# A change to a kernel

A Trainium2 kernel in Tile. Each change is traced through the code before it is run; then its result is given, and at the end why.

## The inputs

From the reference program:

~~~python
D_MODEL = 2048
BATCH = 1
SEQ = 256
DEPTH = 1
MEM_LEN = 256
CONV_WIDTH = 1024
CONV_K = 31
SSM_WIDTH = 1024
SSM_GROUP = 16
SSM_GROUPS = SSM_WIDTH // SSM_GROUP
SSM_STATE = 64
XA_HEADS = 4
XA_HEAD_DIM = D_MODEL // XA_HEADS
D_FF = 5632
FFN_K = 3
EPS = 1e-6
DT_MIN = 1e-3
DT_MAX = 1e-1
IN_COLS = 2 * CONV_WIDTH + SSM_WIDTH + 2 * D_MODEL
kernel_name = "griffin_gated_conformer_s5_hybrid"
_drawn_inputs = setup_inputs
def setup_inputs(seed: int = 0) -> dict:
    key = jax.random.key(seed)
    ks = iter(jax.random.split(key, 40))
    def nrm(shape, scale):
        return jax.random.normal(next(ks), shape, jnp.float32) * scale
    def gain(shape):
        return 1.0 + nrm(shape, 0.02)
    L = DEPTH
    n = jnp.arange(SSM_STATE, dtype=jnp.float32)
    a_re = -0.5 + nrm((L, SSM_GROUPS, SSM_STATE), 0.01)
    a_im = math.pi * n[None, None, :] + nrm((L, SSM_GROUPS, SSM_STATE), 0.01)
    log_dt = jax.random.uniform(next(ks), (L, SSM_GROUPS), jnp.float32,
                                math.log(DT_MIN), math.log(DT_MAX))
    return {
        "x": nrm((BATCH, SEQ, D_MODEL), 1.0),
        "mem": nrm((BATCH, MEM_LEN, D_MODEL), 1.0),
        "mix_norm_g": gain((L, D_MODEL)),
        "w_in": nrm((L, D_MODEL, IN_COLS), D_MODEL ** -0.5),
        "conv_dw_w": nrm((L, CONV_K, CONV_WIDTH), CONV_K ** -0.5),
        "conv_dw_b": nrm((L, CONV_WIDTH), 0.02),
        "conv_ln_g": gain((L, CONV_WIDTH)),
        "conv_ln_b": nrm((L, CONV_WIDTH), 0.02),
        "conv_w_pw": nrm((L, CONV_WIDTH, D_MODEL), CONV_WIDTH ** -0.5),
        "ssm_a_re": a_re,
        "ssm_a_im": a_im,
        "ssm_log_dt": log_dt,
        "ssm_b_re": nrm((L, SSM_GROUPS, SSM_STATE, SSM_GROUP), (2 * SSM_GROUP) ** -0.5),
        "ssm_b_im": nrm((L, SSM_GROUPS, SSM_STATE, SSM_GROUP), (2 * SSM_GROUP) ** -0.5),
        "ssm_c_re": nrm((L, SSM_GROUPS, SSM_GROUP, SSM_STATE), SSM_STATE ** -0.5),
        "ssm_c_im": nrm((L, SSM_GROUPS, SSM_GROUP, SSM_STATE), SSM_STATE ** -0.5),
        "ssm_d": nrm((L, SSM_WIDTH), 1.0),
        "ssm_w_glu": nrm((L, SSM_WIDTH, 2 * D_MODEL), SSM_WIDTH ** -0.5),
        "w_out": nrm((L, D_MODEL, D_MODEL), D_MODEL ** -0.5),
        "xa_norm_g": gain((L, D_MODEL)),
        "mem_norm_g": gain((L, D_MODEL)),
        "xa_w_q": nrm((L, D_MODEL, D_MODEL), D_MODEL ** -0.5),
        "xa_w_kv": nrm((L, D_MODEL, 2 * D_MODEL), D_MODEL ** -0.5),
        "xa_w_o": nrm((L, D_MODEL, D_MODEL), D_MODEL ** -0.5),
        "ffn_norm_g": gain((L, D_MODEL)),
        "ffn_w_up": nrm((L, D_MODEL, 2 * D_FF), D_MODEL ** -0.5),
        "ffn_dw_w": nrm((L, FFN_K, 2 * D_FF), FFN_K ** -0.5),
        "ffn_w_down": nrm((L, D_FF, D_MODEL), D_FF ** -0.5),
        "final_norm_g": gain((D_MODEL,)),
    }
def setup_inputs(seed=0):
    import zlib
    import numpy as np
    out = dict(_drawn_inputs(seed))
    spreads = {}
    factors = {'mix_norm_g': 5.92,
     'conv_dw_b': 4.057,
     'conv_ln_g': 6.924,
     'conv_ln_b': 8.0,
     'ssm_a_re': 8.0,
     'ssm_a_im': 3.495,
     'ssm_log_dt': 3.572,
     'ssm_b_re': 4.967,
     'ssm_b_im': 4.943,
     'ssm_c_re': 4.972,
     'ssm_c_im': 4.917,
     'xa_norm_g': 8.0,
     'mem_norm_g': 8.0,
     'ffn_norm_g': 3.976,
     'final_norm_g': 2.733}
    for name, (base, spread) in spreads.items():
        noise = np.random.default_rng([zlib.crc32(name.encode()), seed]).standard_normal(out[name].shape)
        drawn = base * np.exp(spread * noise) if base else spread * noise
        out[name] = __import__('jax').numpy.asarray(drawn.astype(out[name].dtype))
    for name, factor in factors.items():
        out[name] = (out[name] * factor).astype(out[name].dtype)
    return out
~~~

## The kernel

This version passes the check below.

~~~python
import math
from contextlib import ExitStack
import concourse.bass as bass
import concourse.tile as tile
from concourse import mybir
from concourse._compat import with_exitstack
F32 = mybir.dt.float32
F32R = mybir.dt.float32r
AF = mybir.ActivationFunctionType
ALU = mybir.AluOpType
AX = mybir.AxisListType
PSUM = bass.MemoryType.PSUM
DRAM = bass.MemoryType.DRAM
D = 2048
T = 256
EPS = 1e-6
MAGIC = 12582912.0
TWO_PI = 6.2831850
C1 = 6.28125
C2 = 0.0019353071795864769
PAIRS = (range(0, 6), range(6, 11))
XSCALE = 1.0 / math.sqrt(512.0)
PC = {}
_o = 0
for _n, _w in (("mix_g", 16), ("xa_g", 16), ("mem_g", 16), ("ffn_g", 16), ("fin_g", 16),
               ("cdw", 248), ("cdb", 8), ("lng", 8), ("lnb", 8), ("sd", 8),
               ("a_re", 32), ("a_im", 32), ("ldt", 32), ("fdw", 264)):
    PC[_n] = (_o, _o + _w)
    _o += _w
PCOLS = _o
CCOLS = 128 + 128 + 64
class Body:
    AHEAD = 2
    RAW = 3
    ROOM = 1.5
    def __init__(self, ctx, tc, i, out):
        self.ctx, self.tc, self.i, self.out = ctx, tc, i, out
        nc = self.nc = tc.nc
        self.const = ctx.enter_context(tc.tile_pool(name="const", bufs=1))
        self.wp = ctx.enter_context(tc.tile_pool(name="wp", bufs=1))
        self.xa = ctx.enter_context(tc.tile_pool(name="xa", bufs=1))
        self.sp = ctx.enter_context(tc.tile_pool(name="sp", bufs=1))
        self.mmp = ctx.enter_context(tc.tile_pool(name="mmp", bufs=2, space=PSUM))
        self.axp = ctx.enter_context(tc.tile_pool(name="axp", bufs=4, space=PSUM))
        self.dp = ctx.enter_context(tc.tile_pool(name="dp", bufs=1, space=DRAM))
        self.bg, self.later = [], []
        self.slot = self.loaded = self.prepped = 0
        self.raws, self.split = {}, {}
        self.spare = 0.0
        self.n = 0
        self.plan = self.order()
    def order(self):
        o = []
        def g(w, blocks, kqs):
            o.extend((w, nb, kq) for nb in blocks for kq in kqs)
        k4, k2 = range(4), range(2)
        g("w_in", (4, 5, 2, 0, 3, 1, *range(6, 14)), k4)
        g("xa_w_kv", range(8), k4)
        g("conv_w_pw", range(4), k2)
        for b in range(4):
            g("ssm_w_glu", (4 + b, b), k2)
        g("w_out", range(4), k4)
        g("xa_w_q", range(4), k4)
        g("xa_w_o", (0, 1), range(3))
        g("xa_w_o", (0, 1), (3,))
        g("xa_w_o", (2, 3), k4)
        for pairs in PAIRS:
            for q in pairs:
                g("ffn_w_up", (q, 11 + q), k4)
            g("ffn_w_down", range(4), pairs)
        return o
    def nm(self, s):
        self.n += 1
        return f"{s}_{self.n}"
    def st(self, shape=(128, 4, 256), dt=F32, tag="st", bufs=3):
        return self.sp.tile(list(shape), dt, tag=tag, name=self.nm(tag), bufs=bufs)
    def xc(self):
        return self.st(tag="xc", bufs=2)
    def aux(self):
        return self.axp.tile([128, 512], F32, tag="aux", name=self.nm("aux"))
    def par(self, name, j=0, n=1):
        a = PC[name][0] + j
        return self.prm[:, a:a + n]
    def setup(self):
        nc = self.nc
        self.cst = self.const.tile([128, CCOLS], F32, name="cst")
        self.prm = self.const.tile([128, PCOLS], F32, name="prm")
        self.col = self.const.tile([128, 4], F32, name="col")
        self.ident = self.cst[:, 0:128]
        self.ones = self.cst[:, 128:256]
        self.tv = self.cst[:, 256:320]
        nc.vector.memset(self.col[:, 0:1], EPS)
        nc.vector.memset(self.col[:, 1:2], math.pi / 2)
        self.epsc = self.col[:, 0:1]
        self.hpic = self.col[:, 1:2]
        nc.scalar.activation(self.col[:, 2:3], self.col[:, 0:1], AF.Tanh)
    def defer(self, k, fn, us=0.0):
        self.later.append((self.slot + k, us, fn))
    def spread(self, gen, cost, until):
        self.bg.append([gen, cost, until, 0.0, 0])
        return gen
    def step(self, b):
        try:
            c = next(b[0])
            if c < 0:
                b[4] = self.slot - c
                return 0.0
            b[1] -= c
            b[3] -= c
            return c
        except StopIteration:
            self.bg.remove(b)
            return 0.0
    def pump(self):
        self.spare = min(self.spare, 0.0) + self.ROOM
        for x in [x for x in self.later if x[0] <= self.slot]:
            self.later.remove(x)
            self.spare -= x[1]
            x[2]()
        for b in list(self.bg):
            b[3] += max(b[1], 0.5) / max(1, b[2] - self.slot)
        for b in list(self.bg):
            while b in self.bg and b[3] > 0 and b[4] <= self.slot and self.spare > 0:
                self.spare -= self.step(b)
        self.slot += 1
    def drain(self, g):
        for b in list(self.bg):
            if b[0] is g:
                while b in self.bg:
                    self.step(b)
    def load(self, n):
        while self.loaded < min(n, len(self.plan)):
            w, nb, kq = self.plan[self.loaded]
            raw = self.wp.tile([128, 4, 512], F32, tag="raw", name=self.nm("raw"), bufs=self.RAW)
            if self.loaded == 0:
                for h in range(2):
                    self.nc.sync.dma_start(out=raw[:, 2 * h:2 * h + 2, :], in_=self.i[w][nb, kq][:, 2 * h:2 * h + 2, :])
            else:
                self.nc.sync.dma_start(out=raw, in_=self.i[w][nb, kq])
            self.raws[self.loaded] = raw
            self.loaded += 1
    def prep(self, upto):
        nc = self.nc
        while self.prepped <= upto and self.prepped < 2 * len(self.plan):
            s = self.prepped
            i, h = divmod(s, 2)
            if h == 0:
                self.load(i + self.RAW)
            hi, lo = (self.wp.tile([128, 2, 512], F32R, tag=t, name=self.nm(t), bufs=self.AHEAD + 1) for t in ("hi", "lo"))
            src = self.raws[i][:, 2 * h:2 * h + 2, :]
            nc.scalar.copy(hi, src)
            nc.vector.tensor_sub(lo, src, hi.bitcast(F32))
            self.split[s] = hi, lo
            if h == 1:
                del self.raws[i]
            self.prepped += 1
    def piece(self, w, nb, kq):
        for h in range(2):
            assert self.plan[self.slot // 2] == (w, nb, kq) and self.slot % 2 == h
            self.prep(self.slot + self.AHEAD)
            hi, lo = self.split.pop(self.slot)
            for k in range(2):
                yield 2 * h + k, hi[:, k, :], lo[:, k, :]
            self.pump()
    def mm_piece(self, ps, w, nb, kq, xh, xl, first, last):
        nc = self.nc
        for kt, wh, wl in self.piece(w, nb, kq):
            for ct in range(4):
                o = ps[:, ct // 2, (ct % 2) * 256:(ct % 2) * 256 + 256]
                c = slice(ct * 128, ct * 128 + 128)
                st = first and kt == 0 and ct % 2 == 0
                nc.tensor.matmul(o, wh[:, c], xh[:, kt, :], start=st, stop=False, skip_group_check=True)
                nc.tensor.matmul(o, wh[:, c], xl[:, kt, :], start=False, stop=False, skip_group_check=True)
            for ct in range(4):
                o = ps[:, ct // 2, (ct % 2) * 256:(ct % 2) * 256 + 256]
                c = slice(ct * 128, ct * 128 + 128)
                nc.tensor.matmul(o, wl[:, c], xh[:, kt, :], start=False, stop=last and kt == 3, skip_group_check=True)
    def mm_tile(self):
        return self.mmp.tile([128, 2, 512], F32, tag="mm", name=self.nm("mm"))
    def gemm(self, w, nb, xs, kqs=None, after=None):
        ps = self.mm_tile()
        kqs = list(range(len(xs))) if kqs is None else kqs
        for n, kq in enumerate(kqs):
            self.mm_piece(ps, w, nb, kq, xs[n][0], xs[n][1], n == 0, n == len(kqs) - 1)
            if after is not None:
                after(n)
        return ps.rearrange("p a (b t) -> p (a b) t", b=2)
    def gemm_tok(self, w, nb, xs):
        nc = self.nc
        ps = self.mm_tile()
        for n, (xh, xl) in enumerate(xs):
            for kt, wh, wl in self.piece(w, nb, n):
                for mt in range(2):
                    m = slice(mt * 128, mt * 128 + 128)
                    st = n == 0 and kt == 0
                    nc.tensor.matmul(ps[:, mt, :], xh[:, kt, m], wh, start=st, stop=False)
                    nc.tensor.matmul(ps[:, mt, :], xl[:, kt, m], wh, start=False, stop=False)
                for mt in range(2):
                    m = slice(mt * 128, mt * 128 + 128)
                    nc.tensor.matmul(ps[:, mt, :], xh[:, kt, m], wl, start=False, stop=n == len(xs) - 1 and kt == 3)
        return ps
    def split_tiles(self, pool, tag, c, bufs=1):
        return tuple(pool.tile([128, 4, 256], F32R, tag=f"{tag}{x}{c}", name=self.nm(tag + x), bufs=bufs)
                     for x in "hl")
    def norm_split(self, src, gname, c, hi, lo):
        nc = self.nc
        for j in range(4):
            nc.scalar.activation(hi[:, j, :], src[:, j, :], AF.Copy, scale=self.par(gname, 4 * c + j))
        for j in range(4):
            nc.vector.scalar_tensor_tensor(out=lo[:, j, :], in0=src[:, j, :], scalar=self.par(gname, 4 * c + j),
                                           in1=hi[:, j, :].bitcast(F32), op0=ALU.mult, op1=ALU.subtract)
        self.spare -= 1.6
    def plain_split(self, src, hi, lo):
        self.nc.scalar.copy(hi, src)
        self.nc.vector.tensor_sub(lo, src, hi.bitcast(F32))
        self.spare -= 1.1
    def sq_acc(self, src, acc, first):
        nc = self.nc
        if first:
            nc.scalar.activation(acc, src, AF.Square)
        else:
            sq = self.st()
            nc.scalar.activation(sq, src, AF.Square)
            self.defer(1, lambda: nc.vector.tensor_add(acc, acc, sq), 1.1)
    def acc_tile(self):
        return self.sp.tile([128, 4, 256], F32, tag="acc", name=self.nm("acc"), bufs=1)
    def rs_tile(self):
        return self.sp.tile([128, 256], F32, tag="rs", name=self.nm("rs"), bufs=3)
    def fold(self, acc):
        nc = self.nc
        nc.vector.tensor_add(acc[:, 0:2, :], acc[:, 0:2, :], acc[:, 2:4, :])
        nc.vector.tensor_add(acc[:, 0, :], acc[:, 0, :], acc[:, 1, :])
        return acc[:, 0, :]
    def colsum(self, s):
        ps = self.aux()
        self.nc.tensor.matmul(ps[:, 0:256], self.ones, s, start=True, stop=True)
        return ps[:, 0:256]
    def root(self, ps, n, rs):
        nc = self.nc
        sd = self.rs_tile()
        nc.scalar.activation(sd, ps, AF.Sqrt, scale=1.0 / n, bias=self.epsc)
        nc.vector.reciprocal(rs, sd)
    def rs_later(self, acc, n, at):
        rs = self.rs_tile()
        box = []
        self.defer(at[0], lambda: self.fold(acc), 1.0)
        self.defer(at[1], lambda: box.append(self.colsum(acc[:, 0, :])))
        self.defer(at[2], lambda: self.root(box[0], n, rs), 1.7)
        return rs
    def bc4(self, rs):
        return rs.unsqueeze(1).to_broadcast([128, 4, 256])
    def scaled(self, out, ps, rs):
        self.nc.vector.tensor_tensor(out=out, in0=ps, in1=self.bc4(rs), op=ALU.mult)
        self.spare -= 1.2
    def store(self, dst, src, k=1):
        self.defer(k, lambda: self.nc.sync.dma_start(out=dst, in_=src))
    def ssm_prep(self, P):
        nc, par = self.nc, self.par
        v = nc.vector
        W = P.tile([128, 32, 32], F32, tag="co", name="ssw", bufs=1)
        k = [0]
        def new():
            k[0] += 1
            return W[:, k[0] - 1, :]
        def new4():
            k[0] += 4
            return W[:, k[0] - 4:k[0], :]
        ar, dt, va, th, f, t0, t1 = (new() for _ in range(7))
        ai = par("a_im", 0, 32)
        nc.scalar.activation(dt, par("ldt", 0, 32), AF.Exp)
        v.tensor_scalar(ar, par("a_re", 0, 32), -1e-4, None, ALU.min)
        yield -1
        v.tensor_mul(va, dt, ar)
        v.tensor_mul(th, dt, ai)
        v.tensor_scalar(t0, th, 1.0 / (2 * math.pi), MAGIC, ALU.mult, ALU.add)
        v.tensor_scalar(t0, t0, MAGIC, None, ALU.subtract)
        v.scalar_tensor_tensor(out=t1, in0=t0, scalar=-C1, in1=th, op0=ALU.mult, op1=ALU.add)
        v.scalar_tensor_tensor(out=t1, in0=t0, scalar=-C2, in1=t1, op0=ALU.mult, op1=ALU.add)
        v.tensor_scalar(f, t1, 1.0 / (2 * math.pi), None, ALU.mult)
        yield 0.8
        fk = P.tile([128, 4, 32], F32, name="fk")
        mg = P.tile([128, 4, 32], F32, name="mg")
        vk, rk = new4(), new4()
        for q in range(4):
            v.tensor_scalar(fk[:, q, :], f, float(q + 1), None, ALU.mult)
            v.tensor_scalar(vk[:, q, :], va, float(q + 1), None, ALU.mult)
        v.tensor_scalar(rk, fk, MAGIC, MAGIC, ALU.add, ALU.subtract)
        v.tensor_sub(fk, fk, rk)
        yield 1.0
        yield -1
        th2, sh = new(), new()
        sn, cs = new4(), new4()
        nc.scalar.activation(mg, vk, AF.Exp)
        nc.scalar.activation(th2, va, AF.Tanh, scale=0.5)
        nc.scalar.activation(sh, fk[:, 0, :], AF.Sin, scale=TWO_PI / 2)
        nc.scalar.activation(sn, fk, AF.Sin, scale=TWO_PI)
        nc.scalar.activation(cs, fk, AF.Abs)
        nc.scalar.activation(cs, cs, AF.Sin, scale=-TWO_PI, bias=self.hpic)
        yield -2
        v.tensor_mul(sn, sn, mg)
        v.tensor_mul(cs, cs, mg)
        self.r4, self.f4 = mg[:, 3, :], fk[:, 3, :]
        nr, den, zr, zi = (new() for _ in range(4))
        v.tensor_scalar(t0, th2, -1.0, 1.0, ALU.mult, ALU.add)
        v.reciprocal(t0, t0)
        v.tensor_mul(t0, t0, th2)
        v.tensor_mul(t1, sh, sh)
        v.tensor_mul(t1, t1, mg[:, 0, :])
        v.tensor_sub(nr, t0, t1)
        v.tensor_scalar(nr, nr, 2.0, None, ALU.mult)
        yield 1.3
        ni = sn[:, 0, :]
        v.tensor_mul(den, ar, ar)
        v.tensor_mul(t0, ai, ai)
        v.tensor_add(den, den, t0)
        v.reciprocal(den, den)
        v.tensor_mul(t0, nr, ar)
        v.tensor_mul(t1, ni, ai)
        v.tensor_add(t0, t0, t1)
        v.tensor_mul(zr, t0, den)
        v.tensor_mul(t0, ni, ar)
        v.tensor_mul(t1, nr, ai)
        v.tensor_sub(t0, t0, t1)
        v.tensor_mul(zi, t0, den)
        yield 1.5
        self.apr, self.api, self.apn = (P.tile([128, 32, 3], F32, name=x) for x in ("apr", "api", "apn"))
        self.zpr, self.zpi = (P.tile([128, 32, 5], F32, name=x) for x in ("zpr", "zpi"))
        for q in range(3):
            v.tensor_copy(self.apr[:, :, 2 - q], cs[:, q, :])
            v.tensor_copy(self.api[:, :, 2 - q], sn[:, q, :])
        v.tensor_scalar(self.apn, self.api, -1.0, None, ALU.mult)
        v.tensor_copy(self.zpr[:, :, 0], zr)
        v.tensor_copy(self.zpi[:, :, 0], zi)
        yield 1.0
        for q in range(4):
            a, b = cs[:, q, :], sn[:, q, :]
            v.tensor_mul(t0, zr, a)
            v.tensor_mul(t1, zi, b)
            v.tensor_sub(self.zpr[:, :, q + 1], t0, t1)
            v.tensor_mul(t0, zr, b)
            v.tensor_mul(t1, zi, a)
            v.tensor_add(self.zpi[:, :, q + 1], t0, t1)
            yield 0.7
    def ssm_tiles(self, P):
        nc = self.nc
        self.bp = P.tile([128, 2, 4, 4, 32], F32, name="bp")
        self.ca = [P.tile([128, 2, 4, 5, 32], F32, name=f"ca{x}") for x in range(2)]
        self.tp = [P.tile([128, 4, 4, 32], F32, name=f"tp{x}") for x in range(2)]
        self.xx = P.tile([128, 2, 4, 64], F32, name="xx")
        self.rr = P.tile([128, 4, 64], F32, name="rr")
        for t in [self.bp, self.xx, self.rr] + self.ca + self.tp:
            nc.gpsimd.memset(t, 0.0)
    def ssm(self, P):
        nc = self.nc
        v = nc.vector
        B4 = [128, 4, 64]
        raws, bt = {}, {}
        def load(b):
            raws[b] = P.tile([128, 4, 4, 16], F32, tag="bcraw", name=self.nm("bcraw"), bufs=2)
            nc.sync.dma_start(out=raws[b], in_=self.i["bc"][b])
        def prod(b, pw, x, n):
            m = P.tile([128, 4, 5, 16], F32, tag="cm", name=self.nm("cm"), bufs=2)
            o = m[:, :, 0:n, :]
            v.tensor_tensor(out=o, in0=pw[:, 4 * b:4 * b + 4, :].unsqueeze(3).to_broadcast([128, 4, n, 16]),
                            in1=x.unsqueeze(2).to_broadcast([128, 4, n, 16]), op=ALU.mult)
            return o
        def put(dst, x, y, f):
            for g in range(2):
                h = slice(64 * g, 64 * g + 64)
                f(dst[h, :, :, 16 * g:16 * g + 16], x[h], y[h])
        def setup_b(b):
            br, bi = raws[b][:, 0], raws[b][:, 1]
            for g in range(2):
                h = slice(64 * g, 64 * g + 64)
                nc.scalar.copy(self.bp[h, 0, :, 3, 16 * g:16 * g + 16], br[h])
                nc.scalar.mul(self.bp[h, 1, :, 3, 16 * g:16 * g + 16], bi[h], -1.0)
            put(self.bp[:, 0, :, 0:3], prod(b, self.apr, br, 3), prod(b, self.api, bi, 3), v.tensor_sub)
            yield 1.1
            put(self.bp[:, 1, :, 0:3], prod(b, self.apn, br, 3), prod(b, self.apr, bi, 3), v.tensor_sub)
            yield 1.1
        def setup_c(b):
            cr, ci = raws[b][:, 2], raws[b][:, 3]
            ca = self.ca[b % 2]
            x, y = prod(b, self.zpr, cr, 5), prod(b, self.zpi, ci, 5)
            yield 0.8
            put(ca[:, 0], x, y, v.tensor_sub)
            yield 0.8
            x, y = prod(b, self.zpr, ci, 5), prod(b, self.zpi, cr, 5)
            yield 0.8
            put(ca[:, 1], x, y, v.tensor_add)
            yield 0.8
        def turn_b(b):
            ps = [self.aux() for _ in range(2)]
            for ri in range(2):
                for p in range(4):
                    nc.tensor.transpose(ps[ri][:, p * 128:p * 128 + 128], self.bp[:, ri, p].rearrange("p i c -> p (i c)"), self.ident)
            yield -1
            bt[b] = P.tile([128, 2, 4, 128], F32, tag="bt", name=self.nm("bt"), bufs=1)
            for ri in range(2):
                nc.scalar.copy(bt[b][:, ri], ps[ri].rearrange("p (q s) -> p q s", q=4))
        def direct(b):
            ca, tp = self.ca[b % 2], self.tp[b % 2]
            ps = self.aux()
            for p in range(4):
                for ri in range(2):
                    nc.tensor.matmul(ps[:, p * 32:p * 32 + 32], self.bp[:, ri, p].rearrange("p i c -> p (i c)"),
                                     ca[:, ri, p, 0, :], start=ri == 0, stop=ri == 1)
            yield -1
            gs = P.tile([128, 4, 32], F32, tag="gs", name=self.nm("gs"), bufs=2)
            nc.scalar.copy(gs, ps[:, 0:128].rearrange("p (q c) -> p q c", q=4))
            yield -1
            for j in range(4):
                nc.sync.dma_start(out=tp[0:32 * (j + 1), :, j, :], in_=gs[32 * (3 - j):128, :, :])
        load(0)
        load(1)
        yield -3
        yield from setup_b(0)
        yield from setup_c(0)
        yield -1
        yield from turn_b(0)
        yield from direct(0)
        for b in range(8):
            p4 = slice(4 * b, 4 * b + 4)
            nxt = b + 1 < 8
            ph, rd = (P.tile(B4, F32, tag=t, name=self.nm(t), bufs=1) for t in ("ph", "rd"))
            sn, cs = (P.tile(B4, F32, tag=t, name=self.nm(t), bufs=1) for t in ("tsn", "tcs"))
            v.tensor_tensor(out=ph, in0=self.tv.unsqueeze(1).to_broadcast(B4),
                            in1=self.f4[:, p4].unsqueeze(2).to_broadcast(B4), op=ALU.mult)
            v.tensor_scalar(rd, ph, MAGIC, MAGIC, ALU.add, ALU.subtract)
            v.tensor_sub(ph, ph, rd)
            yield 0.9
            if nxt:
                yield from setup_b(b + 1)
            nc.scalar.activation(sn, ph, AF.Sin, scale=TWO_PI)
            nc.scalar.activation(rd, ph, AF.Abs)
            nc.scalar.activation(cs, rd, AF.Sin, scale=-TWO_PI, bias=self.hpic)
            nc.scalar.copy(self.rr[:, :, 1:64], self.r4[:, p4].unsqueeze(2).to_broadcast([128, 4, 63]))
            bu = self.aux()
            for ri in range(2):
                for p in range(4):
                    o = ri * 256 + p * 64
                    nc.tensor.matmul(bu[:, o:o + 64], bt[b][:, ri, p, :], self.up[:, 4 * b + p, :], start=True, stop=True)
            yield -2
            bu2 = bu.rearrange("p (r t) -> p r t", r=2)
            csb = cs.rearrange("p q t -> p (q t)").unsqueeze(1).to_broadcast([128, 2, 256])
            snb = sn.rearrange("p q t -> p (q t)").unsqueeze(1).to_broadcast([128, 2, 256])
            t1, t2, bb, ww = (P.tile([128, 2, 256], F32, tag=t, name=self.nm(t), bufs=1) for t in ("t1", "t2", "bb", "ww"))
            v.tensor_mul(t1, bu2, csb)
            v.tensor_mul(t2, bu2, snb)
            yield 1.3
            v.tensor_sub(bb[:, 0], t1[:, 0], t2[:, 1])
            v.tensor_add(bb[:, 1], t1[:, 1], t2[:, 0])
            yield 0.7
            rf = self.rr.rearrange("p q t -> p (q t)")
            for ri in range(2):
                v.tensor_tensor_scan(ww[:, ri], rf, bb[:, ri], 0.0, ALU.mult, ALU.add)
            yield 1.2
            if nxt:
                yield from turn_b(b + 1)
            v.tensor_mul(t1, ww, csb)
            v.tensor_mul(t2, ww, snb)
            yield 1.2
            q4 = lambda x: x.rearrange("p (q t) -> p q t", q=4)[:, :, 0:63]
            v.tensor_add(self.xx[:, 0, :, 1:64], q4(t1[:, 0]), q4(t2[:, 1]))
            v.tensor_sub(self.xx[:, 1, :, 1:64], q4(t1[:, 1]), q4(t2[:, 0]))
            yield 0.7
            if nxt:
                yield from setup_c(b + 1)
            else:
                yield -1
            ca, tp = self.ca[b % 2], self.tp[b % 2]
            yps = self.aux()
            for p in range(4):
                o = yps[:, p * 64:p * 64 + 64]
                nc.tensor.matmul(o, tp[:, p].rearrange("p j c -> p (j c)"), self.up[:, 4 * b + p, :], start=True, stop=False)
                for ri in range(2):
                    nc.tensor.matmul(o, ca[:, ri, p, 1:5, :].rearrange("p j c -> p (j c)"), self.xx[:, ri, p, :], start=False, stop=ri == 1)
            yield -1
            ys = P.tile(B4, F32, tag="ys", name=self.nm("ys"), bufs=2)
            nc.scalar.copy(ys, yps[:, 0:256].rearrange("p (q t) -> p q t", q=4))
            yield -1
            for j in range(4):
                nc.sync.dma_start(out=self.yd[b, :, j, :].rearrange("(q c) t -> c q t", q=4), in_=ys[32 * j:32 * j + 32])
            if nxt:
                yield from direct(b + 1)
                if b + 2 < 8:
                    load(b + 2)
    def gelu(self, P):
        nc = self.nc
        gh = P.tile([128, 8, 256], F32R, tag="h", name="gh", bufs=1)
        gl = P.tile([128, 8, 256], F32R, tag="co", name="gl", bufs=1)
        self.gs = [(gh[:, 4 * c:4 * c + 4, :], gl[:, 4 * c:4 * c + 4, :]) for c in range(2)]
        for c in range(2):
            u, y = self.xc(), self.xc()
            nc.sync.dma_start(out=u, in_=self.ud[512 * c:512 * c + 512].rearrange("(k p) i t -> p k (i t)", p=128))
            nc.sync.dma_start(out=y, in_=self.yd[4 * c:4 * c + 4].rearrange("k p i t -> p k (i t)"))
            yield -2
            for k in range(4):
                nc.vector.scalar_tensor_tensor(out=y[:, k, :], in0=u[:, k, :], scalar=self.par("sd", 4 * c + k), in1=y[:, k, :],
                                               op0=ALU.mult, op1=ALU.add)
            yield 1.6
            for k in range(4):
                nc.scalar.activation(u[:, k, :].rearrange("p (t i) -> p i t", i=4),
                                     y[:, k, :].rearrange("p (i t) -> p i t", i=4), AF.Gelu_apprx_tanh)
            nc.scalar.copy(self.gs[c][0], u)
            yield -1
            nc.vector.tensor_sub(self.gs[c][1], u, self.gs[c][0].bitcast(F32))
            yield 1.2
    def conv(self, P):
        nc = self.nc
        v = nc.vector
        co = P.tile([128, 8, 256], F32, tag="co", name="co", bufs=1)
        for k in range(8):
            for j in range(31):
                w = self.cw[:, k * 31 + j:k * 31 + j + 1]
                if j == 0:
                    v.tensor_scalar(co[:, k, :], self.h[:, k, 0:256], w, self.par("cdb", k), ALU.mult, ALU.add)
                else:
                    v.scalar_tensor_tensor(out=co[:, k, :], in0=self.h[:, k, j:j + 256], scalar=w, in1=co[:, k, :],
                                           op0=ALU.mult, op1=ALU.add)
                yield 0.4
        t = self.st()
        v.tensor_add(t, co[:, 0:4, :], co[:, 4:8, :])
        yield 1.1
        s = self.fold(t)
        yield 1.0
        yield -1
        ps = self.colsum(s)
        yield -1
        mb = self.rs_tile()
        nc.scalar.mul(mb, ps, 1.0 / 1024)
        yield -1
        sq = []
        for c in range(2):
            x = co[:, 4 * c:4 * c + 4, :]
            v.tensor_sub(x, x, self.bc4(mb))
            yield 1.1
            yield -1
            sq.append(self.st())
            nc.scalar.activation(sq[c], x, AF.Square)
        yield -1
        v.tensor_add(sq[0], sq[0], sq[1])
        yield 1.1
        s = self.fold(sq[0])
        yield 1.0
        yield -1
        ps = self.colsum(s)
        yield -1
        rs = self.rs_tile()
        self.root(ps, 1024, rs)
        yield 1.7
        ch = P.tile([128, 8, 256], F32R, tag="ch", name="ch", bufs=1)
        cl = P.tile([128, 8, 256], F32R, tag="cl", name="cl", bufs=1)
        self.cs = [(ch[:, 4 * c:4 * c + 4, :], cl[:, 4 * c:4 * c + 4, :]) for c in range(2)]
        for c in range(2):
            x = co[:, 4 * c:4 * c + 4, :]
            v.tensor_mul(x, x, self.bc4(rs))
            yield 1.1
            t = self.st()
            for k in range(4):
                nc.scalar.activation(t[:, k, :], x[:, k, :], AF.Silu, scale=self.par("lng", 4 * c + k),
                                     bias=self.par("lnb", 4 * c + k))
            nc.scalar.copy(self.cs[c][0], t)
            yield -1
            v.tensor_sub(self.cs[c][1], t, self.cs[c][0].bitcast(F32))
            yield 1.1
    def mix(self):
        nc, i = self.nc, self.i
        v = nc.vector
        with self.tc.tile_pool(name="p1", bufs=1) as P:
            ng = PC["cdw"][0]
            nc.sync.dma_start(out=self.prm[:, 0:ng], in_=i["prm"][:, 0:ng])
            xs, xr = [], []
            acc = self.acc_tile()
            def load_x(c):
                x = self.xc() if c < 2 else self.st()
                nc.sync.dma_start(out=x, in_=i["x"][:, 4 * c:4 * c + 4, :])
                xr.append(x)
            def split_x(c):
                xs.append(self.split_tiles(self.xa, "a", c))
                self.norm_split(xr[c], "mix_g", c, *xs[c])
            load_x(0)
            self.load(1)
            load_x(1)
            self.load(2)
            load_x(2)
            nc.sync.dma_start(out=self.cst, in_=i["cst"])
            load_x(3)
            split_x(0)
            self.prep(1)
            nc.sync.dma_start(out=self.prm[:, ng:], in_=i["prm"][:, ng:])
            self.sq_acc(xr[0], acc, True)
            split_x(1)
            self.ssm_tiles(P)
            h = self.h = P.tile([128, 8, 286], F32, tag="h", name="h", bufs=1)
            nc.gpsimd.memset(h[:, :, 0:30], 0.0)
            def first(n):
                if n == 0:
                    self.sq_acc(xr[1], acc, False)
                    split_x(2)
                if n == 1:
                    self.sq_acc(xr[2], acc, False)
                    split_x(3)
                    self.sq_acc(xr[3], acc, False)
                    self.rs_at = self.rs_later(acc, D, (2, 3, 3))
            self.cw = P.tile([128, 248], F32, name="cw")
            self.up = P.tile([128, 32, 64], F32, name="up")
            ud = self.ud = self.dp.tile([1024, 4, 64], F32, name="ud")
            self.yd = self.dp.tile([8, 128, 4, 64], F32, name="yd")
            rs1 = P.tile([128, 256], F32, name="rs1")
            def put_u(b, ub):
                db = ud[512 * b:512 * b + 512]
                self.store(db.rearrange("(k p) i t -> p k (i t)", p=128), ub)
                for q in range(4):
                    self.store(self.up[32 * q:32 * q + 32, 16 * b:16 * b + 16, :], db[:, q, :].rearrange("(q c) t -> c q t", c=32), 4)
            for b in range(2):
                ps = self.gemm("w_in", 4 + b, xs, range(4), after=first if b == 0 else None)
                if b == 0:
                    v.tensor_copy(rs1, self.rs_at)
                    v.tensor_scalar(self.cw, self.par("cdw", 0, 248), 0.5, None, ALU.mult)
                    prep = self.spread(self.ssm_prep(P), 9.0, 18)
                ub = self.st()
                for k in range(4):
                    v.tensor_tensor(out=ub[:, k, :].rearrange("p (i t) -> p t i", i=4),
                                    in0=ps[:, k, :].rearrange("p (t i) -> p t i", i=4),
                                    in1=rs1.rearrange("p (t i) -> p t i", i=4), op=ALU.mult)
                self.spare -= 1.6
                put_u(b, ub)
            ssm = None
            for b in range(2):
                ps = self.gemm("w_in", 2 + b, xs)
                if b == 0:
                    self.drain(prep)
                    ssm = self.spread(self.ssm(P), 96.0, 176)
                th = self.st()
                self.scaled(th, ps, rs1)
                nc.scalar.activation(th, th, AF.Tanh, scale=0.5)
                ps = self.gemm("w_in", b, xs)
                a = self.st()
                self.scaled(a, ps, rs1)
                v.scalar_tensor_tensor(out=h[:, 4 * b:4 * b + 4, 30:286], in0=th, scalar=1.0, in1=a, op0=ALU.add, op1=ALU.mult)
                self.spare -= 1.1
            conv = self.spread(self.conv(P), 114.0, 166)
            gd = self.dp.tile([8, 128, 1024], F32, name="gd")
            ms, mr = [], []
            def load_m(c):
                mr.append(self.xc())
                nc.sync.dma_start(out=mr[c], in_=i["mem"][:, 4 * c:4 * c + 4, :])
            def split_m(c):
                ms.append(self.split_tiles(self.xa, "a", c))
                self.norm_split(mr[c], "mem_g", c, *ms[c])
                self.sq_acc(mr[c], macc, c == 0)
                if c + 2 < 4:
                    self.defer(1, lambda: load_m(c + 2))
            macc = self.acc_tile()
            for b in range(8):
                if b == 7:
                    load_m(0)
                    load_m(1)
                ps = self.gemm("w_in", 6 + b, xs, after=(lambda n: split_m(n - 1) if n else None) if b == 7 else None)
                g = self.st()
                self.scaled(g, ps, rs1)
                nc.scalar.activation(g, g, AF.Tanh, scale=0.5)
                self.store(gd[b], g.rearrange("p k t -> p (k t)"))
            self.kd = self.dp.tile([4, 128, 1024], F32, name="kd")
            self.vd = self.dp.tile([4, 128, 1024], F32, name="vd")
            rsc = P.tile([128, 4], F32, name="rsc")
            box = []
            def mem_cols():
                pc = self.aux()
                for mt in range(2):
                    nc.tensor.matmul(pc[:, 2 * mt:2 * mt + 2], macc[:, 0, mt * 128:mt * 128 + 128], self.ones[:, 0:2], start=True, stop=True)
                box.append(pc)
            def mem_root():
                nc.scalar.activation(rsc, box[0][:, 0:4], AF.Sqrt, scale=1.0 / D, bias=self.epsc)
                v.reciprocal(rsc, rsc)
            def mem_last(n):
                if n == 0:
                    split_m(3)
                    box2.append(self.rs_later(macc, D, (2, 3, 4)))
                    self.defer(3, mem_cols)
                    self.defer(4, mem_root)
            box2 = []
            for b in range(4):
                ps = self.gemm("xa_w_kv", b, ms, range(4), after=mem_last if b == 0 else None)
                t = self.st()
                self.scaled(t, ps, box2[0])
                self.store(self.kd[b], t.rearrange("p k t -> p (k t)"))
            for b in range(4):
                ps = self.gemm_tok("xa_w_kv", 4 + b, ms)
                t = self.st([128, 2, 512])
                for mt in range(2):
                    nc.scalar.activation(t[:, mt, :], ps[:, mt, :], AF.Copy, scale=rsc[:, 2 * mt:2 * mt + 1])
                self.store(self.vd[b], t.rearrange("p k t -> p (k t)"))
            self.drain(conv)
            gelu = self.spread(self.gelu(P), 6.0, 190)
            def load_g(b):
                g = P.tile([128, 4, 256], F32, tag="gt", name=self.nm("gt"), bufs=1)
                nc.sync.dma_start(out=g, in_=gd[b].rearrange("p (k t) -> p k t", k=4))
                return g
            ts = []
            g = load_g(0)
            for b in range(4):
                ps = self.gemm("conv_w_pw", b, self.cs)
                t = self.xa.tile([128, 4, 256], F32, tag=f"al{b}", name=self.nm("t1"), bufs=1)
                v.scalar_tensor_tensor(out=t, in0=g, scalar=1.0, in1=ps, op0=ALU.add, op1=ALU.mult)
                self.spare -= 1.2
                ts.append(t)
                g = load_g(b + 1)
            self.drain(ssm)
            self.drain(gelu)
            self.m = []
            for b in range(4):
                ps = self.gemm("ssm_w_glu", 4 + b, self.gs)
                tg = self.st()
                nc.scalar.activation(tg, ps, AF.Tanh, scale=0.5)
                ps = self.gemm("ssm_w_glu", b, self.gs)
                v.scalar_tensor_tensor(out=tg, in0=tg, scalar=1.0, in1=ps, op0=ALU.add, op1=ALU.mult)
                v.scalar_tensor_tensor(out=tg, in0=g, scalar=1.0, in1=tg, op0=ALU.add, op1=ALU.mult)
                v.scalar_tensor_tensor(out=tg, in0=ts[b], scalar=2.0, in1=tg, op0=ALU.mult, op1=ALU.add)
                self.spare -= 3.5
                if b < 3:
                    g = load_g(5 + b)
                hl = self.split_tiles(self.xa, "a", b)
                self.plain_split(tg, *hl)
                self.m.append(hl)
    def resid(self, b, gname, acc, hl):
        x = self.res[:, 4 * b:4 * b + 4, :]
        if hl is not None:
            self.norm_split(x, gname, b, *hl)
        self.sq_acc(x, acc, b == 0)
    def attend(self, A, xs, rs):
        nc = self.nc
        v = nc.vector
        kv, qs, sm, os_, pts, pvs = {}, {}, {}, {}, {}, {}
        def t4(tag, dt=F32R, shape=(128, 4, 256), bufs=2):
            return A.tile(list(shape), dt, tag=tag, name=self.nm(tag), bufs=bufs)
        def load(h):
            k = self.xc()
            nc.sync.dma_start(out=k, in_=self.kd[h].rearrange("p (k t) -> p k t", k=4))
            kv[h] = t4("kh"), t4("kl")
            self.defer(2, lambda: self.plain_split(k, *kv[h]))
        def loadv(h):
            x = self.xc()
            nc.sync.dma_start(out=x, in_=self.vd[h].rearrange("p (k t) -> p k t", k=4))
            hl = t4("vh", bufs=1), t4("vl", bufs=1)
            self.defer(2, lambda: self.plain_split(x, *hl))
            kv[h] += tuple(y.rearrange("p a t -> p (a t)").rearrange("p (m n) -> p m n", m=2) for y in hl)
        def query(h, after=None):
            ps = self.gemm("xa_w_q", h, xs, after=after)
            q = self.st()
            self.scaled(q, ps, rs)
            qs[h] = t4("qh"), t4("ql")
            self.plain_split(q, *qs[h])
        def score(h):
            kh, kl = kv[h][:2]
            qh, ql = qs[h]
            ps = self.aux()
            for tt in range(2):
                s = slice(tt * 128, tt * 128 + 128)
                for kt in range(4):
                    o = ps[:, tt * 256:tt * 256 + 256]
                    nc.tensor.matmul(o, qh[:, kt, s], kh[:, kt, :], start=kt == 0 and tt == 0, stop=False, skip_group_check=True)
                    nc.tensor.matmul(o, qh[:, kt, s], kl[:, kt, :], start=False, stop=False, skip_group_check=True)
                    nc.tensor.matmul(o, ql[:, kt, s], kh[:, kt, :], start=False, stop=kt == 3, skip_group_check=True)
            sm[h] = ps
        def soft1(h):
            ps = sm[h]
            c = A.tile([128, 8], F32, tag="cc", name=self.nm("cc"), bufs=2)
            v.tensor_reduce(c[:, 0:2], ps.rearrange("p (a m) -> p a m", a=2), AX.X, ALU.max)
            v.tensor_scalar(c[:, 2:4], c[:, 0:2], -XSCALE, None, ALU.mult)
            p = t4("p", F32, (128, 2, 256), 1)
            for tt in range(2):
                nc.scalar.activation(p[:, tt, :], ps[:, tt * 256:tt * 256 + 256], AF.Exp, scale=XSCALE,
                                     bias=c[:, 2 + tt:3 + tt], accum_out=c[:, 4 + tt:5 + tt])
            sm[h] = p, c
        def soft2(h):
            p, c = sm[h]
            v.reciprocal(c[:, 6:8], c[:, 4:6])
            for tt in range(2):
                v.tensor_scalar(p[:, tt, :], p[:, tt, :], c[:, 6 + tt:7 + tt], None, ALU.mult)
        def turn(h):
            pt = pts[h] = self.aux()
            for mt in range(2):
                for tt in range(2):
                    o = mt * 256 + tt * 128
                    nc.tensor.transpose(pt[:, o:o + 128], sm[h][0][:, tt, mt * 128:mt * 128 + 128], self.ident)
        def psplit(h):
            ph, pl = (t4(x, shape=(128, 2, 256), bufs=1) for x in ("pth", "ptl"))
            self.plain_split(pts[h].rearrange("p (a t) -> p a t", a=2), ph, pl)
            pts[h] = ph, pl
        def mixv(h):
            vh, vl = kv[h][2:]
            ph, pl = pts[h]
            pvs[h] = [self.aux(), self.aux()]
            for half in range(2):
                ps = pvs[h][half]
                for hh in range(2):
                    ht = half * 2 + hh
                    s = slice(ht * 128, ht * 128 + 128)
                    o = ps[:, hh * 256:hh * 256 + 256]
                    for mt in range(2):
                        nc.tensor.matmul(o, vh[:, mt, s], ph[:, mt, :], start=mt == 0 and hh == 0, stop=False, skip_group_check=True)
                        nc.tensor.matmul(o, vh[:, mt, s], pl[:, mt, :], start=False, stop=False, skip_group_check=True)
                        nc.tensor.matmul(o, vl[:, mt, s], ph[:, mt, :], start=False, stop=mt == 1, skip_group_check=True)
        def osplit(h):
            os_[h] = self.split_tiles(self.xa, "a", h)
            for half in range(2):
                self.plain_split(pvs[h][half].rearrange("p (a t) -> p a t", a=2), os_[h][0][:, 2 * half:2 * half + 2, :],
                                 os_[h][1][:, 2 * half:2 * half + 2, :])
        def head(h, at):
            self.defer(1, lambda: loadv(h))
            for k, fn, us in zip(at, (score, soft1, soft2, turn, psplit, mixv, osplit), (0, 0.8, 0.6, 0, 0, 0, 0)):
                self.defer(k, lambda fn=fn: fn(h), us)
        w = "xa_w_o"
        pss = {}
        def outp(b, kq):
            if kq == 0:
                pss[b] = self.mm_tile()
            self.mm_piece(pss[b], w, b, kq, os_[kq][0], os_[kq][1], kq == 0, kq == 3)
            if kq == 3:
                done(b, pss[b].rearrange("p a (b t) -> p (a b) t", b=2))
        acc = self.acc_tile()
        xs2 = []
        def done(b, ps):
            x = self.res[:, 4 * b:4 * b + 4, :]
            v.tensor_add(x, ps, x)
            self.spare -= 1.2
            hl = self.split_tiles(self.xb, "b", b)
            xs2.append(hl)
            self.resid(b, "ffn_g", acc, hl)
        def nxt(h):
            def f(n):
                if n == 1:
                    load(h)
            return f
        slow = (2, 4, 5, 6, 7, 8, 10)
        load(0)
        for h in range(4):
            query(h, nxt(h + 1) if h < 3 else None)
            head(h, slow if h < 3 else (1, 2, 3, 4, 5, 7, 8))
        for b in (0, 1):
            for k in range(3):
                outp(b, k)
        outp(0, 3)
        outp(1, 3)
        for b in (2, 3):
            for k in range(4):
                outp(b, k)
        return xs2, self.rs_later(acc, D, (2, 3, 4))
    def ffn(self, F, xs, rs):
        nc = self.nc
        v = nc.vector
        buf = [[F.tile([128, 4, 258], F32, name=f"up{a}{b}") for b in range(2)] for a in range(2)]
        for a in buf:
            for t in a:
                nc.gpsimd.memset(t[:, :, 0:2], 0.0)
        def taps(c, u, s, q, ks):
            for k in ks:
                for tap in (1, 2):
                    v.scalar_tensor_tensor(out=c[:, k, :], in0=u[:, k, tap:tap + 256], scalar=self.par("fdw", (44 * s + 4 * q + k) * 3 + tap),
                                           in1=c[:, k, :], op0=ALU.mult, op1=ALU.add)
        def gate(cv, hl):
            v.tensor_mul(cv[1], cv[0], cv[1])
            self.plain_split(cv[1], *hl)
        acc = self.acc_tile()
        for pairs in PAIRS:
            act = []
            for q in pairs:
                cv = []
                for s in range(2):
                    ps = self.gemm("ffn_w_up", 11 * s + q, xs)
                    u = buf[s][q % 2]
                    self.scaled(u[:, :, 2:258], ps, rs)
                    c = F.tile([128, 4, 256], F32, tag=f"cv{s}", name=self.nm("cv"), bufs=2)
                    for k in range(4):
                        nc.scalar.activation(c[:, k, :], u[:, k, 0:256], AF.Copy, scale=self.par("fdw", (44 * s + 4 * q + k) * 3))
                    self.defer(1, lambda c=c, u=u, s=s, q=q: taps(c, u, s, q, (0, 1)), 1.6)
                    self.defer(2, lambda c=c, u=u, s=s, q=q: taps(c, u, s, q, (2, 3)), 1.6)
                    cv.append(c)
                n = len(act)
                hl = self.split_tiles(self.xa, "a", n) if n < 4 else self.split_tiles(F, "f", n)
                self.defer(3, lambda c=cv[0]: nc.scalar.activation(c, c, AF.Silu))
                self.defer(4, lambda cv=cv, hl=hl: gate(cv, hl), 1.2)
                act.append(hl)
            last = pairs[-1] == 10
            for b in range(4):
                ps = self.gemm("ffn_w_down", b, act, list(pairs))
                x = self.res[:, 4 * b:4 * b + 4, :]
                v.tensor_add(x, ps, x)
                self.spare -= 1.2
                if last:
                    self.resid(b, None, acc, None)
                    for k in range(4):
                        nc.scalar.activation(x[:, k, :], x[:, k, :], AF.Copy, scale=self.par("fin_g", 4 * b + k))
        while self.later:
            self.slot += 1
            self.pump()
        s = self.fold(acc)
        rs = self.rs_tile()
        self.root(self.colsum(s), D, rs)
        for b in range(4):
            x = self.res[:, 4 * b:4 * b + 4, :]
            v.tensor_mul(x, x, self.bc4(rs))
            nc.sync.dma_start(out=self.out[:, 4 * b:4 * b + 4, :], in_=x)
    def run(self):
        with self.tc.manual_schedule():
            self.whole()
    def whole(self):
        nc, i = self.nc, self.i
        v = nc.vector
        self.setup()
        self.mix()
        with self.tc.tile_pool(name="p2", bufs=1) as P2:
            self.res = P2.tile([128, 16, 256], F32, name="res")
            self.xb = P2
            acc = self.acc_tile()
            xs = []
            for b in range(4):
                x0 = self.xc()
                nc.sync.dma_start(out=x0, in_=i["x"][:, 4 * b:4 * b + 4, :])
                ps = self.gemm("w_out", b, self.m)
                x = self.res[:, 4 * b:4 * b + 4, :]
                v.scalar_tensor_tensor(out=x, in0=ps, scalar=0.25, in1=x0, op0=ALU.mult, op1=ALU.add)
                self.spare -= 1.2
                hl = self.split_tiles(P2, "b", b)
                self.resid(b, "xa_g", acc, hl)
                xs.append(hl)
            rs = self.rs_later(acc, D, (2, 3, 4))
            with self.tc.tile_pool(name="pa", bufs=1) as A:
                xs, rs = self.attend(A, xs, rs)
            with self.tc.tile_pool(name="pf", bufs=1) as F:
                self.ffn(F, xs, rs)
@with_exitstack
def trunk_kernel(ctx: ExitStack, tc: tile.TileContext, ins, out):
    Body(ctx, tc, ins, out).run()
def _pieces(w):
    import numpy as np
    k, n = w.shape
    return np.ascontiguousarray(w.reshape(k // 512, 4, 128, n // 512, 512).transpose(3, 0, 2, 1, 4))
def _cols(a):
    a = a.reshape(-1, a.shape[-1])
    return a.reshape(a.shape[0], -1, 128).transpose(2, 1, 0).reshape(128, -1)
def _layout(inputs):
    import numpy as np
    z = {k: np.asarray(v) for k, v in inputs.items()}
    d = {}
    for k in ("w_in", "conv_w_pw", "ssm_w_glu", "w_out", "xa_w_q", "xa_w_kv", "xa_w_o", "ffn_w_up", "ffn_w_down"):
        d[k] = _pieces(z[k][0])
    for k in ("x", "mem"):
        d[k] = np.ascontiguousarray(z[k][0].T.reshape(16, 128, 256).transpose(1, 0, 2))
    def pairs(a):
        return a.reshape(32, 128).T
    ldt = np.repeat(z["ssm_log_dt"][0][:, None], 64, axis=1)
    d["prm"] = np.ascontiguousarray(np.concatenate([
        _cols(z["mix_norm_g"]), _cols(z["xa_norm_g"]), _cols(z["mem_norm_g"]), _cols(z["ffn_norm_g"]), _cols(z["final_norm_g"][None]),
        _cols(z["conv_dw_w"][0]), _cols(z["conv_dw_b"]), _cols(z["conv_ln_g"]), _cols(z["conv_ln_b"]), _cols(z["ssm_d"]),
        pairs(z["ssm_a_re"][0]), pairs(z["ssm_a_im"][0]), pairs(ldt), _cols(z["ffn_dw_w"][0])], axis=1))
    bc = []
    for k in ("ssm_b_re", "ssm_b_im", "ssm_c_re", "ssm_c_im"):
        a = z[k][0]
        if k[4] == "c":
            a = a.transpose(0, 2, 1)
        bc.append(a.reshape(8, 4, 128, 16))
    d["bc"] = np.ascontiguousarray(np.stack(bc).transpose(1, 3, 0, 2, 4))
    cst = np.zeros((128, CCOLS), np.float32)
    cst[:, 0:128] = np.eye(128)
    cst[:, 128:256] = 1.0
    cst[:, 256:320] = np.arange(64) - 32
    d["cst"] = cst
    return d
def kernel(**inputs):
    import numpy as np
    import concourse.bacc as bacc
    from concourse.bass_utils import run_bass_kernel_spmd
    d = _layout(inputs)
    nc = bacc.Bacc("TRN2", target_bir_lowering=False, num_devices=1)
    arrays, ins = {}, {}
    for k, a in d.items():
        arrays[f"in_{k}_dram"] = a
        ins[k] = nc.dram_tensor(f"in_{k}_dram", a.shape, mybir.dt.from_np(a.dtype), kind="ExternalInput").ap()
    out = nc.dram_tensor("out_dram", (128, 16, 256), F32, kind="ExternalOutput").ap()
    with tile.TileContext(nc) as tc:
        trunk_kernel(tc, ins, out)
    r = run_bass_kernel_spmd(nc, [arrays], core_ids=[0])
    o = r.results[0]["out_dram"]
    return np.ascontiguousarray(o.transpose(2, 1, 0).reshape(1, 256, 2048))
~~~

## The check

Each version is built for the chip and then run in the instruction-level simulator with its race detector on. The run must end, and the outputs must be finite and agree with the reference within bounds. A version can fail by a data race, a semaphore race, a deadlock, NaN or inf, wrong values, a read of memory that it has not written, or a refusal by the build. The simulator fills memory that was never written with NaN and refuses most reads of bytes that still belong to an earlier tile. Tile gives a tile its slot at its first write; tiles of one tag take their slots in the order in which the code first writes them, while other ready work may be reordered; a deadlock over slots is found when the kernel is built.

## Change 1, to the kernel above

~~~diff
--- before.py
+++ after.py
@@ -32,7 +32,7 @@
 class Body:
     AHEAD = 2
     RAW = 3
-    ROOM = 1.5
+    ROOM = 1.7
     def __init__(self, ctx, tc, i, out):
         self.ctx, self.tc, self.i, self.out = ctx, tc, i, out
         nc = self.nc = tc.nc
@@ -119,7 +119,7 @@
             x[2]()
         for b in list(self.bg):
             b[3] += max(b[1], 0.5) / max(1, b[2] - self.slot)
-        for b in list(self.bg):
+        for b in sorted(self.bg, key=lambda b: b[2]):
             while b in self.bg and b[3] > 0 and b[4] <= self.slot and self.spare > 0:
                 self.spare -= self.step(b)
         self.slot += 1
@@ -640,7 +640,7 @@
                 self.scaled(a, ps, rs1)
                 v.scalar_tensor_tensor(out=h[:, 4 * b:4 * b + 4, 30:286], in0=th, scalar=1.0, in1=a, op0=ALU.add, op1=ALU.mult)
                 self.spare -= 1.1
-            conv = self.spread(self.conv(P), 114.0, 166)
+            conv = self.spread(self.conv(P), 114.0, 158)
             gd = self.dp.tile([8, 128, 1024], F32, name="gd")
             ms, mr = [], []
             def load_m(c):
~~~

### Trace

1. The diff, hunk by hunk.
 - `ROOM = 1.7`: background budget per slot in `pump`.
 - `sorted(self.bg, key=lambda b: b[2])`: generators are served by deadline instead of by age.
 - `spread(self.conv(P), 114.0, 158)`: conv deadline 166 becomes 158. This moves the conv, ssm and gelu instructions, with tags `st`, `rs`, `aux`, `co`, `h`, `xc` and DRAM tiles `ud`, `yd`.

2. Slots, two per piece: `w_in` takes 0 to 112, `xa_w_kv` takes 112 to 176, and `conv_w_pw` takes 176 to 192. ssm starts at 24 (until 176), conv at 48 (158), gelu at 176 (190). `drain(conv)` is at 176, while `drain(ssm)` and `drain(gelu)` are at 192. The sorted order is conv, ssm, gelu; before it was ssm, conv, gelu.

3. Does earlier conv overfill `st` (3)? Conv costs 248*0.4 = 99.2 plus about 12.5, so its tail begins near slot 144. There `sq[0]` and `sq[1]` live beside one `t` of `gemm_tok`, whose store is deferred by 1. That makes three. The `sq_acc` tiles belong to slots near 106 to 115. No fourth live tile appears.

4. `rs` (3): `box2[0]` is last read at slot 144. `mb` dies before `root` takes `sd`, so at most three are live. `aux` (4): `turn_b` holds two, `colsum` one, and another user at most one. Both fit.

5. `co`: `W` dies with `drain(prep)`, and conv's `co` dies by `drain(conv)`, before gelu's `gl`. `h` follows the same drain. `self.cs` is complete before `conv_w_pw`. These hold in any order of service.

6. Who writes `yd` before gelu reads it? ssm writes `self.yd[b, :, j, :]` at the end of trip b. gelu reads `self.yd[4 * c:4 * c + 4]`, and its `spread` comes before `self.drain(ssm)`. Only the pacing puts ssm's eight trips in front. Tile can order a read only after writes already issued.

7. ssm cost: `setup_b` 2.2, `setup_c` 3.2 and the body 6.0 make 11.4 per trip, 91.2 in all. Its own pace is 96/152 = 0.63 per slot. With first claim on 1.5 per slot, the old order kept that pace and finished near 176 or earlier.

8. New order, slots 48 to 158: supply is 110*1.7 = 187. Conv takes about 112. Main takes 12 `scaled` at 1.2 (14.4) plus the mem splits, adds, fold and root (about 12.4), together 27. About 48 remains for ssm, added to about 15 done by slot 48.

9. `self.spare = min(self.spare, 0.0) + self.ROOM` throws unused room away. Each trip has about five `yield -1` and one `yield -2`, and each abandons what conv left in that slot, on average up to about 0.66. At about 3 lost per trip, the 48 yields about 36 to 40 of work. ssm stands near 51 to 55 at slot 158, with about three trips left; the lossless ceiling is 63, still 28 short.

10. Slots 158 onward: a trip needs 11.4/1.7, about 7 slots, plus about 3 lost at waits, so about 10 slots. Trips 5 to 7 then end near 190. Trips 0 to 3 are stored well before 176, so gelu's c = 0 read is covered.

11. gelu by hand: at 176 `b[3]` = 6/14 = 0.43, it loads c = 0 and waits to 178. At 178 `b[3]` is 1.39 and the multiply-add leaves -0.21. At 179 the activations run; at 180 the subtract leaves -0.57. At 182 `b[3]` is 0.19 and c = 1 issues its reads of `yd[4:8]`. Could ssm, served first, hold gelu off? Whenever ssm yields -1 or -2 it leaves the loop with `spare` above zero, and gelu gets the turn; about seven such turns occur per trip. A delay of a few slots is plausible, holding it off until 190 is not.

12. So the c = 1 `dma_start(out=y, ...)` precedes the stores of trip 7 and probably trip 6. Those bytes of `yd` were never written, and the simulator's fill is NaN. The later store is ordered after the read, so no race is involved.

13. Weighing: slot capacity and tag reuse hold. The exposed access is gelu's `yd[4:8]` read near slot 182 against ssm ending near 190. The count is an estimate with several slots of margin. The forecast is NaN from the unwritten DRAM rows, with the unwritten read itself as the nearest alternative label.

Verdict before the run: it produces NaN or inf (chance of passing: 27 in 100).

### Result

The version produced NaN or inf.

~~~text
NonfiniteError: yd_153 has 98304 nan elements, 75%
~~~

## Trying a fix

Step 12 found it. 98304 at 75% means 131072 elements, the size of `yd[4:8]`; three of its four 32768-element rows were unwritten, likely trips 5 to 7. A repair must make `gelu` wait for `ssm` itself; waiting inside `gelu` keeps the changed pacing and every deadline.

~~~diff
--- before.py
+++ after.py
@@ -486,6 +486,8 @@
                 if b + 2 < 8:
                     load(b + 2)
-    def gelu(self, P):
-        nc = self.nc
+    def gelu(self, P, ssm):
+        nc = self.nc
+        while any(b[0] is ssm for b in self.bg):
+            yield -1
         gh = P.tile([128, 8, 256], F32R, tag="h", name="gh", bufs=1)
         gl = P.tile([128, 8, 256], F32R, tag="co", name="gl", bufs=1)
@@ -694,5 +696,5 @@
                 self.store(self.vd[b], t.rearrange("p k t -> p (k t)"))
             self.drain(conv)
-            gelu = self.spread(self.gelu(P), 6.0, 190)
+            gelu = self.spread(self.gelu(P, ssm), 6.0, 190)
             def load_g(b):
                 g = P.tile([128, 4, 256], F32, tag="gt", name=self.nm("gt"), bufs=1)
~~~

`gelu` now issues no read of `yd` until `ssm` has left `self.bg`, so every store precedes it in program order and Tile orders the DMAs. The wait ends: `drain(ssm)` stands before `drain(gelu)`. If `ssm` runs to slot 192, both drain there, back to back; `xc` still holds two tiles per trip, and `aux` has only `ssm` as user. Nothing before slot 176 moves. The remaining risk is a second fault hidden behind the NaN. Chance of passing: 90 in 100.

The patched version passed the check.

The run confirms that `gelu` now issues its reads of `yd` after the stores; the patched version was not run on a chip. The "must" of the try is too strong: the first version has no such wait and passes, because its pacing puts the stores first. The patch cures the fault with more order than needed: the c = 0 read waits for all eight trips though it needs four, so any overlap of `gelu` with later `ssm` trips is given up. Its deadline of 190 stands, but the work may fall to `drain(gelu)`.

## Why change 1 failed

The deciding rule is issue order: a read issued before its write can only be ordered ahead of it, and no added semaphore moves the data back. It comes from Tile ordering accesses as the code issues them. Before the change, pacing alone put the stores first: order of service, budget and deadline. A chip would be harmed (not run): gelu would take stale DRAM bytes into `self.gs`.

The trace in hindsight. Steps 6 and 11 decided it, and the forecast cause is borne out by the patched version, which passed. Step 10's "11.4/1.7, about 7 slots" is false after slot 176: each `conv_w_pw` block also takes 1.2 over four slots, leaving 1.4 per slot, or about 8 slots. Its "about 3 lost at waits" is too low as well: the four waits in a row from `yps` to the end of `direct(b + 1)` cost ssm three whole slots, the `yield -2` costs a fourth, and parts of other slots are lost besides. Step 12's "trip 7 and probably trip 6" undercounts: three blocks were missing, so trips 5, 6 and 7 if the view is c = 1. Step 10's "Trips 0 to 3 are stored well before 176" stays an estimate, since the message would also fit c = 0 with only trip 0 stored. The ssm loss in step 9 was a guess, and steps 9 and 10 together put ssm too far ahead. From 51 to 55 at slot 158 and about 10 slots per trip, trip 5 would be stored near slot 176, before the read that step 11 puts at 182 or a little later. No second fault showed once the read waited.

To carry over. When a change alters budgets, deadlines or service order of interleaved generators, find each DRAM or tile handoff between them and check whether a drain, a wait or a counter issues the write before the read; where pacing alone does, recount the order under the new numbers.
